# Rework of the GLA query-key buffers and the shared `pair` tile, the attention query-norm matmuls, and the order of the opening norm and gate-rank phase

A Trainium2 kernel in raw Bass, reviewed for correctness before it was run.

## The reference

~~~python
import jax, jax.numpy as jnp
from jax import lax
import numpy as np
D_MODEL = 2048
BATCH = 1
SEQ = 1024
DEPTH = 2
CHUNK = 64
N_A_LAYERS = DEPTH // 2
N_B_LAYERS = DEPTH - N_A_LAYERS
RMS_EPS = 1e-6
GLA_HEADS = 4
GLA_DK = (D_MODEL // 2) // GLA_HEADS
GLA_DV = D_MODEL // GLA_HEADS
GLA_QK_W = GLA_HEADS * GLA_DK
GLA_V_W = GLA_HEADS * GLA_DV
GLA_GATE_RANK = 16
GLA_TAU = 16.0
GLA_IN_W = 2 * GLA_QK_W + 2 * GLA_V_W + GLA_GATE_RANK
SWA_Q_HEADS = 32
SWA_KV_HEADS = 4
SWA_GROUP = SWA_Q_HEADS // SWA_KV_HEADS
SWA_HEAD_DIM = D_MODEL // SWA_Q_HEADS
SWA_W = SWA_Q_HEADS * SWA_HEAD_DIM
WINDOW = 128
WINDOW_CHUNKS = WINDOW // CHUNK
NEG_INF = -1e30
kernel_name = "yoco_gla_swa_sink_hybrid"
def _rms_norm(x, gain):
    xf = x.astype(jnp.float32)
    y = xf * lax.rsqrt(jnp.mean(xf * xf, axis=-1, keepdims=True) + RMS_EPS)
    return (y * gain.astype(jnp.float32)).astype(x.dtype)
def _to_chunk_heads(t, n_heads, dh):
    b, s, _ = t.shape
    return t.reshape(b, s // CHUNK, CHUNK, n_heads, dh).transpose(1, 0, 3, 2, 4)
def _gla_layer(x, norm_g, w_in, w_alpha_up, b_alpha, out_norm_g, w_out):
    b, s, _ = x.shape
    f32 = jnp.float32
    h = _rms_norm(x, norm_g)
    proj = jnp.einsum('bsd,de->bse', h, w_in)
    q, k, v, g, a_low = jnp.split(
        proj, [GLA_QK_W, 2 * GLA_QK_W, 2 * GLA_QK_W + GLA_V_W, 2 * GLA_QK_W + 2 * GLA_V_W], axis=-1)
    log_alpha = jax.nn.log_sigmoid(
        (jnp.einsum('bsr,re->bse', a_low, w_alpha_up) + b_alpha).astype(f32)) / GLA_TAU
    q = _to_chunk_heads(q.astype(f32), GLA_HEADS, GLA_DK) * (GLA_DK ** -0.5)
    k = _to_chunk_heads(k.astype(f32), GLA_HEADS, GLA_DK)
    v = _to_chunk_heads(v.astype(f32), GLA_HEADS, GLA_DV)
    la = _to_chunk_heads(log_alpha, GLA_HEADS, GLA_DK)
    cum = jnp.cumsum(la, axis=3)
    total = cum[:, :, :, -1:, :]
    k_dec = k * jnp.exp(total - cum)
    chunk_decay = jnp.exp(total[:, :, :, 0, :])
    def step(state, inp):
        qc, kc, vc, dc = inp
        state = dc[..., None] * state + jnp.einsum('bhck,bhcv->bhkv', kc, vc)
        return state, jnp.einsum('bhck,bhkv->bhcv', qc, state)
    init = jnp.zeros((b, GLA_HEADS, GLA_DK, GLA_DV), f32)
    _, o = lax.scan(step, init, (q, k_dec, v, chunk_decay))
    o = o.transpose(1, 0, 3, 2, 4).reshape(b, s, GLA_HEADS, GLA_DV)
    o = _rms_norm(o, out_norm_g).reshape(b, s, GLA_V_W)
    o = o * jax.nn.silu(g.astype(f32))
    return x + jnp.einsum('bse,ed->bsd', o.astype(x.dtype), w_out)
def _shared_kv(x, kv_norm_g, w_kv, k_norm_g):
    b, s, _ = x.shape
    n = s // CHUNK
    h = _rms_norm(x, kv_norm_g)
    kv = jnp.einsum('bsd,de->bse', h, w_kv)
    k, v = jnp.split(kv, 2, axis=-1)
    k = _rms_norm(k.reshape(b, s, SWA_KV_HEADS, SWA_HEAD_DIM), k_norm_g).astype(jnp.float32)
    v = v.reshape(b, s, SWA_KV_HEADS, SWA_HEAD_DIM).astype(jnp.float32)
    kc = k.reshape(b, n, CHUNK, SWA_KV_HEADS, SWA_HEAD_DIM)
    vc = v.reshape(b, n, CHUNK, SWA_KV_HEADS, SWA_HEAD_DIM)
    pad = lambda t, w: jnp.pad(t, ((0, 0), (w, 0), (0, 0), (0, 0), (0, 0)))[:, :n]
    offs = list(range(WINDOW_CHUNKS - 1, -1, -1))
    k_win = jnp.concatenate([pad(kc, w) for w in offs], axis=2)
    v_win = jnp.concatenate([pad(vc, w) for w in offs], axis=2)
    key_off = jnp.repeat(jnp.arange(WINDOW_CHUNKS - 1, -1, -1), CHUNK)
    valid = jnp.arange(n)[:, None] >= key_off[None, :]
    return k_win, v_win, valid
def _swa_layer(x, norm_g, w_in, q_norm_g, sinks, w_out, k_win, v_win, valid):
    b, s, _ = x.shape
    n = s // CHUNK
    f32 = jnp.float32
    h = _rms_norm(x, norm_g)
    proj = jnp.einsum('bsd,de->bse', h, w_in)
    q, g = jnp.split(proj, [SWA_W], axis=-1)
    q = _rms_norm(q.reshape(b, s, SWA_Q_HEADS, SWA_HEAD_DIM), q_norm_g).astype(f32)
    q = q.reshape(b, n, CHUNK, SWA_KV_HEADS, SWA_GROUP, SWA_HEAD_DIM)
    scores = jnp.einsum('bnckgd,bnwkd->bnkgcw', q, k_win) * (SWA_HEAD_DIM ** -0.5)
    scores = jnp.where(valid[None, :, None, None, None, :], scores, NEG_INF)
    sink = sinks.astype(f32).reshape(SWA_KV_HEADS, SWA_GROUP)[None, None, :, :, None, None]
    m = jnp.maximum(jnp.max(scores, axis=-1, keepdims=True), sink)
    e = jnp.exp(scores - m)
    probs = e / (jnp.sum(e, axis=-1, keepdims=True) + jnp.exp(sink - m))
    o = jnp.einsum('bnkgcw,bnwkd->bnckgd', probs, v_win).reshape(b, s, SWA_W)
    o = o * jax.nn.silu(g.astype(f32))
    return x + jnp.einsum('bse,ed->bsd', o.astype(x.dtype), w_out)
def setup_inputs(seed: int = 0) -> dict:
    key = jax.random.key(seed)
    ks = jax.random.split(key, 16)
    nrm = lambda k, shape, scale: jax.random.normal(k, shape, jnp.float32) * scale
    gain = lambda k, shape: 1.0 + 0.05 * jax.random.normal(k, shape, jnp.float32)
    return {
        "x": nrm(ks[0], (BATCH, SEQ, D_MODEL), 1.0),
        "a_norm": gain(ks[1], (N_A_LAYERS, D_MODEL)),
        "a_w_in": nrm(ks[2], (N_A_LAYERS, D_MODEL, GLA_IN_W), D_MODEL ** -0.5),
        "a_w_alpha_up": nrm(ks[3], (N_A_LAYERS, GLA_GATE_RANK, GLA_QK_W), GLA_GATE_RANK ** -0.5),
        "a_b_alpha": nrm(ks[4], (N_A_LAYERS, GLA_QK_W), 0.1),
        "a_out_norm": gain(ks[5], (N_A_LAYERS, GLA_DV)),
        "a_w_out": nrm(ks[6], (N_A_LAYERS, GLA_V_W, D_MODEL), GLA_V_W ** -0.5),
        "kv_norm": gain(ks[7], (D_MODEL,)),
        "w_kv": nrm(ks[8], (D_MODEL, 2 * SWA_KV_HEADS * SWA_HEAD_DIM), D_MODEL ** -0.5),
        "k_norm": gain(ks[9], (SWA_HEAD_DIM,)),
        "b_norm": gain(ks[10], (N_B_LAYERS, D_MODEL)),
        "b_w_in": nrm(ks[11], (N_B_LAYERS, D_MODEL, 2 * SWA_W), D_MODEL ** -0.5),
        "b_q_norm": gain(ks[12], (N_B_LAYERS, SWA_HEAD_DIM)),
        "b_sinks": nrm(ks[13], (N_B_LAYERS, SWA_Q_HEADS), 0.5),
        "b_w_out": nrm(ks[14], (N_B_LAYERS, SWA_W, D_MODEL), SWA_W ** -0.5),
    }
def reference(x, a_norm, a_w_in, a_w_alpha_up, a_b_alpha, a_out_norm, a_w_out,
              kv_norm, w_kv, k_norm, b_norm, b_w_in, b_q_norm, b_sinks, b_w_out):
    h = x
    k_win = v_win = valid = None
    for layer in range(DEPTH):
        if layer < N_A_LAYERS:
            h = _gla_layer(h, a_norm[layer], a_w_in[layer], a_w_alpha_up[layer],
                           a_b_alpha[layer], a_out_norm[layer], a_w_out[layer])
        else:
            if layer == N_A_LAYERS:
                k_win, v_win, valid = _shared_kv(h, kv_norm, w_kv, k_norm)
            j = layer - N_A_LAYERS
            h = _swa_layer(h, b_norm[j], b_w_in[j], b_q_norm[j], b_sinks[j], b_w_out[j],
                           k_win, v_win, valid)
    return h
_drawn_inputs = setup_inputs
def setup_inputs(seed=0):
    import zlib
    import numpy as np
    out = dict(_drawn_inputs(seed))
    spreads = {}
    factors = {'kv_norm': 8.0, 'k_norm': 8.0, 'b_norm': 8.0, 'b_q_norm': 8.0, 'b_sinks': 8.0}
    for name, (base, spread) in spreads.items():
        noise = np.random.default_rng([zlib.crc32(name.encode()), seed]).standard_normal(out[name].shape)
        drawn = base * np.exp(spread * noise) if base else spread * noise
        out[name] = __import__('jax').numpy.asarray(drawn.astype(out[name].dtype))
    for name, factor in factors.items():
        out[name] = (out[name] * factor).astype(out[name].dtype)
    return out
~~~

## The kernel before

This version passed the check below.

Parts that the change does not touch are left out, as marked.

~~~python
import concourse.bass as bass
from concourse import mybir
from contextlib import ExitStack
F32 = mybir.dt.float32
F32R = mybir.dt.float32r
ALU = mybir.AluOpType
ACT = mybir.ActivationFunctionType
AX = mybir.AxisListType
def trunk_kernel(nc, x, a_norm, a_w_in, a_w_alpha_up, a_b_alpha, a_out_norm, a_w_out,
                 kv_norm, w_kv, k_norm, b_norm, b_w_in, b_q_norm, b_sinks, b_w_out, out):
    P = 128
    SEQ, D = x.shape[1], x.shape[2]
    KT = D // P
    ST = SEQ // P
    HALF = 512
    NH = SEQ // HALF
    UK, BC = 4, 256
    NU = KT // UK
    CT = BC // P
    CHUNK = 64
    GH, DK, DV = 4, 256, 512
    RANK = a_w_alpha_up.shape[1]
    TAU = 16.0
    HD = 64
    KVH = 4
    QCT = 4
    EPS = 1e-6
    NQ, NK_, NV_, NG_ = GH * DK // BC, GH * DK // BC, GH * DV // BC, GH * DV // BC
# ... lines 29 to 36 left out
    END = OB0 + D // BC
    def scratch(name, shape):
        return nc.dram_tensor(name, shape, F32).ap()
# ... lines 40 to 52 left out
    with ctx:
        def sb(name, shape, dt=F32):
            return ctx.enter_context(nc.sbuf_tensor(name, shape, dt))
        def sem(name):
            return ctx.enter_context(nc.semaphore(name))
        XH = sb("XH", [P, KT, SEQ], F32R)
        XL = sb("XL", [P, KT, SEQ], F32R)
        WRAW = sb("WRAW", [P, NU, UK, BC])
        WHI = sb("WHI", [P, 2, UK, BC], F32R)
        WLO = sb("WLO", [P, 2, UK, BC], F32R)
        RSTD = sb("RSTD", [P, SEQ])
        WORK = sb("WORK", [P, 10240])
# ... lines 65 to 67 left out
        NR = 3 * KT + DV // P + GH * DK // P + 2
# ... lines 69 to 79 left out
        XB = (4, 5, 6, 0)
# ... lines 81 to 87 left out
        PS = ctx.enter_context(nc.psum_tensor("PS", [P, 8, 512], F32))
        NX = 5
# ... lines 90 to 99 left out
        sqsum = WORK[:, 8192:9216]
        state = WORK[:, 0:4096].rearrange("p (h i v) -> p h i v", h=GH, i=2)
        gq = WORK[:, 4096:5120].rearrange("p (h i s) -> p h i s", h=GH, i=2)
        gk = WORK[:, 5120:6144].rearrange("p (h k) -> p h k", h=GH)
        gv = WORK[:, 6144:8192].rearrange("p (h v) -> p h v", h=GH)
        gg = WORK[:, 8192:9216].rearrange("p (n i s) -> p n i s", n=2, i=4)
        gkt = WORK[:, 9216:10240].rearrange("p (h i s) -> p h i s", h=GH, i=2)
        spare = WRAW[:, 0].rearrange("p k c -> p (k c)")
        onrm, ogate = spare[:, 0:512], spare[:, 512:1024]
        qs = RSTD[:, 0:512].rearrange("p (n i s) -> p n i s", n=2, i=2)
        q1 = RSTD[:, 512:768].rearrange("p (n i s) -> p n i s", n=2, i=2)
        qk = RSTD[:, 768:1024].rearrange("p (n s) -> p n s", n=2)
        aq = [WORK[:, at:at + 2048].rearrange("p (t c x) -> p t c x", t=ST, c=2) for at in (2048, 4096)]
        ae = WORK[:, 6144:7168].rearrange("p (n g k) -> p n g k", n=2, g=4)
        apt = WORK[:, 7168:7680].rearrange("p (g r) -> p g r", g=4)
        aq2 = WORK[:, 7680:8192].rearrange("p (n c x) -> p n c x", n=2, c=2)
        ak = WORK[:, 8192:9216]
        av = WORK[:, 9216:10240].rearrange("p (c t d) -> p c t d", c=2, t=ST)
        v_pe = sem("v_pe")
        v_ok = sem("v_ok")
        consts_in = sem("consts_in")
        zeroed = sem("zeroed")
        x_in = [sem(f"x_in{i}") for i in range(NX)]
        x_tr = sem("x_tr")
        x_hi = sem("x_hi")
# ... lines 125 to 156 left out
        l_dve = sem("l_dve")
        l_cum = sem("l_cum")
        l_exp = sem("l_exp")
        l_ok = sem("l_ok")
        res_in = sem("res_in")
        sum_ok = sem("sum_ok")
        rel_in = [sem(f"rel_in{i}") for i in range(2)]
        r_hi = sem("r_hi")
        r_lo = sem("r_lo")
        g_init = sem("g_init")
        qkv_in = [sem(f"qkv_in{i}") for i in range(GH)]
        gg_in = [sem(f"gg_in{i}") for i in range(2)]
        kt_st = sem("kt_st")
        k2_ok = sem("k2_ok")
        gs_ok = sem("gs_ok")
        qk_pe = sem("qk_pe")
        qk_ok = sem("qk_ok")
        kv_pe = sem("kv_pe")
        st_up = sem("st_up")
        o_pe = sem("o_pe")
        o_ss = sem("o_ss")
        o_rt = sem("o_rt")
# ... lines 179 to 204 left out
        NCONST = 11
        LEAD = 4
        def gla_item(t, h, back, heads=GH):
            if back > h:
                t, h = t - 1, h + heads
# ... lines 210 to 236 left out
        def _(sp):
            def load_w(w, nb, b, first=False):
                for u in range(NU):
                    load_unit(w, nb, b, u, first)
            def load_unit(w, nb, b, u, first=False):
                if not first:
                    sp.wait_ge(w_lo, (nb - 1) * NU + u + 1)
# ... lines 244 to 259 left out
            def load_x(t):
                if t >= NX:
                    sp.wait_ge(x_sq, t - NX + 1)
                sp.dma_start(xin[:, t % NX], x2d[t * P:(t + 1) * P, :]).then_inc(x_in[t % NX], 16)
            load_x(0)
            load_x(1)
# ... lines 266 to 319 left out
            def load_head(t, h):
                if not isinstance(t, int):
                    sp.wait_ge(o_pe, 4 * t + h - 3)
                tile = bass.ds(t * P, P)
                for dst, src in ((gq, qa_s), (gkt, kt_s)):
                    sp.dma_start(dst[:, h], src[h * DK:(h + 1) * DK, tile].rearrange("(i p) s -> p i s", p=P)
                                 ).then_inc(qkv_in[h], 16)
                sp.dma_start(gk[:, h], ka_s[tile, h * DK:(h + 1) * DK]).then_inc(qkv_in[h], 16)
                sp.dma_start(gv[:, h], va_s[tile, h * DV:(h + 1) * DV]).then_inc(qkv_in[h], 16)
            def load_gate(t, h):
                if not isinstance(t, int) or h >= 2:
                    sp.wait_ge(o_gt, 4 * t + h - 1)
                sp.dma_start(gg[:, h % 2], ga_s[h * DV:(h + 1) * DV, bass.ds(t * P, P)]
                             .rearrange("(i p) s -> p i s", p=P)).then_inc(gg_in[h % 2], 16)
            sp.wait_ge(kt_st, 16 * GH)
            sp.wait_ge(stored, 16 * (OA0 - 2))
            for h in range(GH):
# ... lines 337 to 345 left out
            for h in range(2):
                load_gate(*gla_item(ST, h, 2))
            def load_res(src, nb, b, first, work_free=None):
                if first:
                    sp.wait_ge(*work_free)
# ... lines 351 to 355 left out
            with sp.Fori(OA0 + 1, KV0) as nb:
                load_w(wa_out_w, nb, nb - OA0)
                load_res(xT_s, nb, nb - OA0, False)
                store_T(x1_s, nb - 1, nb - (1 + OA0))
            def reload_tiles(src, base, loads, w, nb):
                sp.wait_ge(stored, 16 * (nb - 1))
                for kt in range(KT - 2):
                    if kt >= 2:
                        sp.wait_ge(r_lo, base + kt - 1)
                    sp.dma_start(reload_[:, kt % 2], src[kt * P:(kt + 1) * P, :]).then_inc(rel_in[kt % 2], 16)
                    if kt in loads:
# ... lines 367 to 442 left out
            store_T(ob_s, OB0 - 1, D // BC - 1)
            load_res(x1_s, OB0, 0, True, (out_ready, OB0))
            with sp.Fori(OB0 + 1, END) as nb:
                load_w(wb_out_w, nb, nb - OB0)
                load_res(x1_s, nb, nb - OB0, False)
                store_N(out2d, nb - 1, nb - (1 + OB0))
            store_N(out2d, END - 1, D // BC - 1)
            sp.wait_ge(stored, 16 * END)
        @block.gpsimd
        def _(pool):
            nc.gpsimd.memset(ident[:, :], 0.0).then_inc(zeroed, 1)
            nc.gpsimd.memset(ones[:, :], 1.0).then_inc(zeroed, 1)
            nc.gpsimd.memset(pair[:, :], 1.0).then_inc(zeroed, 1)
            nc.gpsimd.memset(eps_t[:, :], EPS).then_inc(zeroed, 1)
            nc.gpsimd.memset(mhalf[:, :], -0.5).then_inc(zeroed, 1)
            pool.wait_ge(zeroed, 5)
            nc.gpsimd.affine_select(out=ident[:, :], in_=ident[:, :], compare_op=ALU.not_equal, fill=1.0, base=0,
                                    pattern=[[-1, P]], channel_multiplier=1).then_inc(zeroed, 1)
            nc.gpsimd.affine_select(out=pair[:, 64:128], in_=pair[:, 64:128], compare_op=ALU.is_ge, fill=0.0,
                                    base=-64, pattern=[[0, 64]], channel_multiplier=1).then_inc(zeroed, 1)
            nc.gpsimd.affine_select(out=pair[:, 0:64], in_=pair[:, 0:64], compare_op=ALU.is_ge, fill=0.0,
                                    base=63, pattern=[[0, 64]], channel_multiplier=-1).then_inc(zeroed, 1)
            pool.wait_ge(x_lo, 4 * ST)
            pool.wait_ge(x_sq, ST)
            for kt in range(KT):
                if kt >= 4:
                    pool.wait_ge(x_st[kt % 4], 16 * (kt // 4))
                nc.gpsimd.tensor_tensor(xsum[:, kt % 4], XH[:, kt, :].bitcast(F32), XL[:, kt, :].bitcast(F32), ALU.add
                                        ).then_inc(x_sum, 1)
            for h in range(GH):
                pool.wait_ge(acc_free, 4 * (KA0 + h) + 8)
                pool.wait_ge(l_log, 6 * h + 6)
                for i in range(CT):
                    src, dst = (b[:, i].rearrange("p (t c s) -> p t c s", c=2, s=CHUNK) for b in (stageT, bufA))
                    d1 = dc[:, 2 * h + i, :].rearrange("p (t c) -> p t c", c=2)[:, :, 1]
                    nc.gpsimd.tensor_tensor(dst[:, :, 0], src[:, :, 0],
# ... lines 479 to 481 left out
            def scale_q(t, h):
                pool.wait_ge(qkv_in[h], 64 * t + 64)
                if not (isinstance(t, int) and 4 * t + h < 2):
                    pool.wait_ge(o_pe, 4 * t + h - 1)
                tile = bass.ds(t, 1)
                q = gq[:, h].rearrange("p i (c s) -> p i c s", c=2)
                d = dcum[:, 2 * h:2 * h + 2, tile, :].rearrange("p n o c -> p n (o c)")
                nc.gpsimd.tensor_tensor(qs[:, h % 2].rearrange("p i (c s) -> p i c s", c=2), q,
                                        d.unsqueeze(3).to_broadcast([P, 2, 2, CHUNK]), ALU.mult)
                d1 = dc[:, 2 * h:2 * h + 2, :].rearrange("p n (t c) -> p n t c", c=2)[:, :, tile, 1]
                nc.gpsimd.tensor_tensor(q1[:, h % 2], q[:, :, 1], d1.to_broadcast([P, 2, CHUNK]), ALU.mult
                                        ).then_inc(gs_ok, 1)
            pool.wait_ge(g_init, 3)
            for h in range(GH):
                scale_q(0, h)
            with pool.Fori(1, ST) as t:
                for h in range(GH):
                    scale_q(t, h)
            pool.wait_ge(o_lo, 4 * ST)
            nc.gpsimd.memset(sqsum, 0.0).then_inc(sum_ok, 1)
            with pool.Fori(OA0, KV0) as nb:
                for i in range(CT):
                    if i == 0:
                        pool.wait_ge(sq_done, nb - OA0 + 1)
                    pool.wait_ge(sum_ok, (nb - OA0) * 2 + i + 1)
                    nc.gpsimd.tensor_tensor(sqsum, sqsum, bufB[:, i], ALU.add).then_inc(sum_ok, 1)
            def squares(h, e, t, n):
                pool.wait_ge(q_in[e], 16 * h + 16)
                q = aq[e][:, t]
                nc.gpsimd.tensor_tensor(aq2[:, n_par(t)], q, q, ALU.mult).then_inc(a_q2, 1)
            def n_par(t):
                return t % 2
            def att_pool(h, e, s):
                last = item(h, e, s, 1)
                if last:
                    _, _, t, n = last
                    pool.wait_ge(a_rc, n + 1)
                    if t == 0:
                        pool.wait_ge(a_ez, zeros_of(last))
                    nc.gpsimd.tensor_tensor(ae[:, t % 2], ae[:, t % 2],
                                            st2[:, t % 2, 7].unsqueeze(2).to_broadcast([P, 4, P]),
                                            ALU.mult).then_inc(a_pr, 1)
                now = item(h, e, s, 0)
                if now:
                    _, _, t, n = now
                    pool.wait_ge(a_ms, n + 1)
                    nc.gpsimd.tensor_tensor(st2[:, t % 2, 1], st2[:, t % 2, 0], mhalf[:, :], ALU.pow
                                            ).then_inc(a_rq, 1)
                    if t == 0:
                        if not (isinstance(n, int) and n < 2):
                            pool.wait_ge(a_tr, n - 1)
                        one = ones[:, :].rearrange("p (a k) -> p a k", a=2)
                        nc.gpsimd.tensor_tensor(ae[:, 0].rearrange("p (a c) k -> p a c k", a=2)[:, :, 0, 0:CHUNK],
# ... lines 535 to 538 left out
            def zeros_of(it):
                return 2 * it[0] + it[1] + 1
            pool.wait_ge(out_ready, QB0 + 1)
            pool.wait_ge(stored, 16 * (KV0 + 1))
            nc.gpsimd.memset(av[0:64, 0, 0], 0.0).then_inc(a_vz, 1)
            squares(0, 0, 0, 0)
            for s in range(4, 8):
# ... lines 546 to 554 left out
        def _(act):
            def split_hi(nb, u, gain):
# ... lines 557 to 565 left out
                if gain is None:
                    nc.scalar.copy(WHI[:, u % 2], WRAW[:, u]).then_inc(w_hi, 1)
                    return
                for k in range(UK):
# ... lines 570 to 583 left out
            def square(nb, k):
                act.wait_ge(acc_free, 4 * nb + 8)
                nc.scalar.activation(bufB, stageT, ACT.Square).then_inc(sq_done, 1)
            def roots(nb, k):
                for j in range(4):
                    act.wait_ge(n_ready, 4 * k + j + 1)
                    last = nc.scalar.activation(bufA[:, j // 2, (j % 2) * HALF:(j % 2 + 1) * HALF], PS[:, 4 + j, :],
                                                ACT.Sqrt, scale=1.0 / HD, bias=eps_t[:, 0:1])
                last.then_inc(n_root, 1)
            def silu(nb, k):
                act.wait_ge(acc_free, 4 * nb + 8)
                nc.scalar.activation(stageT, stageT, ACT.Silu).then_inc(out_ready, 1)
            act.wait_ge(zeroed, 8)
            for t in range(ST):
                for q in range(4):
                    i = 4 * t + q
                    act.wait_ge(x_tr, i + 1)
                    nc.scalar.copy(XH[:, 4 * q:4 * q + 4, t * P:(t + 1) * P],
                                   PS[:, XB[i % 4], :].rearrange("p (k s) -> p k s", k=4)).then_inc(x_hi, 1)
                nc.scalar.activation(xin[:, t % NX], xin[:, t % NX], ACT.Square,
                                     accum_out=ssq[:, t:t + 1]).then_inc(x_sq, 1)
                if t == 2:
                    act.wait_ge(wa_sc, 3)
                    for i, w in enumerate(wcat):
                        nc.scalar.copy(w[:, :, 0:RANK], wa[:, 8 * i:8 * i + 8, :]).then_inc(wa_hi, 1)
                if t == ST - 2:
                    splits(0, g_a, 0)
            act.wait_ge(ss_pe, 1)
            for j in range(NH):
                nc.scalar.activation(RSTD[:, j * HALF:(j + 1) * HALF], PS[:, 4 + 2 * j, :], ACT.Sqrt,
                                     scale=1.0 / D, bias=eps_t[:, 0:1]).then_inc(ms_rt, 1)
            act.wait_ge(al_pe, 1)
            splits(0, g_a, 1, 2, 3)
            splits(1, g_a, 0)
            with act.Fori(1, KA0) as nb:
                splits(nb, g_a, 1, 2, 3)
                splits(nb + 1, g_a, 0)
            for nb in range(KA0, VA0):
# ... lines 622 to 629 left out
                for i in range(2):
                    act.wait_ge(l_log, 6 * h + i + 1)
                    nc.scalar.activation(bufA[:, i], bufA[:, i], ACT.Ln, bias=ones[:, 0:1]).then_inc(l_log, 1)
                splits(nb, g_a, 3)
                for i in range(2):
# ... lines 635 to 655 left out
                splits(nb, g_a, 1, 2, 3)
                splits(nb + 1, g_a, 0)
                silu(nb, nb - GA0)
            splits(OA0 - 1, g_a, 1, 2, 3)
            splits(OA0, g_o, 0)
            silu(OA0 - 1, NG_ - 1)
            def gla_qk(t, h):
                n = 4 * t + h
                act.wait_ge(qk_pe, n + 1)
                if not (isinstance(n, int) and n < 2):
                    act.wait_ge(o_pe, n - 1)
                nc.scalar.copy(qk[0:64, h % 2, :], PS[0:64, 7, 0:P])
                nc.scalar.copy(qk[64:128, h % 2, CHUNK:P], PS[64:128, 7, CHUNK:P]).then_inc(qk_ok, 1)
            def gla_out(t, h):
                n = 4 * t + h
                act.wait_ge(o_pe, n + 1)
                if not isinstance(n, int) or n >= 1:
                    act.wait_ge(o_tr, n)
                nc.scalar.activation(onrm, PS[:, 4 + h % 2, :], ACT.Square,
                                     accum_out=st1[:, h:h + 1]).then_inc(o_ss, 1)
                act.wait_ge(o_ss, n + 1)
                nc.scalar.activation(st1[:, h:h + 1], st1[:, h:h + 1], ACT.Sqrt, scale=1.0 / DV,
# ... lines 678 to 686 left out
            def gla_act(t, h):
                for stage, back in ((gla_hi, 3), (gla_qk, 0), (gla_out, 1)):
                    it = gla_item(t, h, back)
                    if it:
                        stage(*it)
            act.wait_ge(g_init, 3)
            gla_steps(act, gla_act, 3)
            with act.Fori(OA0, KV0 - 1) as nb:
# ... lines 695 to 698 left out
                act.wait_ge(sq_done, nb - (OA0 - 1))
                nc.scalar.copy(eps_t[:, 0:1], eps_t[:, 0:1]).then_inc(out_ready, 1)
            nb = KV0 - 1
            def tiles_hi(base, nb, kts):
                for kt in kts:
                    if kt // UK < NU - 1:
# ... lines 705 to 707 left out
                    if kt < KT - 2:
                        act.wait_ge(rel_in[kt % 2], (112 if base else 0) + 16 * (kt // 2 + 1))
                        src = reload_[:, kt % 2]
                    else:
                        src = stageT[:, kt % 2]
                    nc.scalar.copy(XH[:, kt, :], src).then_inc(r_hi, 1)
            splits(nb, g_o, 1, 2)
            tiles_hi(0, nb, range(0, 4))
# ... lines 716 to 721 left out
            act.wait_ge(sq_done, nb - (OA0 - 1))
            nc.scalar.copy(eps_t[:, 0:1], eps_t[:, 0:1]).then_inc(out_ready, 1)
            splits(KV0, g_kv, 1)
            tiles_hi(0, nb, range(10, 16))
# ... lines 726 to 744 left out
            def att_act(h, e, s):
# ... lines 746 to 752 left out
                if it:
                    _, _, t, n = it
                    act.wait_ge(a_tr, n + 1)
                    if not (isinstance(n, int) and n == 0):
                        act.wait_ge(a_pv, n)
                    nc.scalar.copy(apt, PS[:, 6, :].rearrange("p (g r) -> p g r", g=4)).then_inc(a_cp, 1)
                it = item(h, e, s, 0)
                if it:
# ... lines 761 to 811 left out
        def _(dve):
# ... lines 813 to 860 left out
            def constants():
                dve.wait_ge(v_pe, 2)
                nc.vector.tensor_copy(vcols[:, :], PS[:, 1, 0:NR]).then_inc(v_ok, 1)
                for half in range(2):
                    rows = slice(half * HD, (half + 1) * HD)
                    heads = PS[rows, 1, 256:256 + KVH * 8].rearrange("p (b i a) -> p i b a", i=2, a=2)[:, half]
                    nc.vector.tensor_copy(sinks[rows].rearrange("p b (a c) -> p b a c", a=2),
                                          heads.unsqueeze(3).to_broadcast([HD, D // BC, 2, 2])).then_inc(v_ok, 1)
                dve.wait_ge(v_ok, 3)
                nc.vector.tensor_tensor(wa[:, :, :], wa[:, :, :], g_a.unsqueeze(2).to_broadcast([P, KT, RANK]),
                                        ALU.mult).then_inc(wa_sc, 1)
                nc.vector.tensor_scalar(nsinks[:, :, :], sinks[:, :, :], -1.0, None, ALU.mult).then_inc(wa_sc, 1)
                nc.vector.scalar_tensor_tensor(kgain[:, 0:1], vcols[:, NR - 2:NR - 1], HD ** -0.5,
                                               vcols[:, NR - 1:NR], ALU.mult, ALU.mult).then_inc(wa_sc, 1)
            for i in range(4 * ST):
                t, q = i // 4, i % 4
# ... lines 877 to 886 left out
                nc.vector.tensor_tensor(XL[dst], PS[:, XB[i % 4], :].rearrange("p (k s) -> p k s", k=4),
                                        XH[dst].bitcast(F32), ALU.subtract).then_inc(x_lo, 1)
            splits(0, g_a, 0)
            splits(0, g_a, 1)
# ... lines 891 to 894 left out
            dve.wait_ge(rstd_ok, NH)
            dve.wait_ge(al_pe, 1)
            nc.vector.memset(wup, 0.0).then_inc(al_ok, 1)
            for j in range(NH):
# ... lines 899 to 910 left out
            for nb in range(KA0, VA0):
# ... lines 912 to 923 left out
                for i in range(2):
                    z, e = bufB[:, i], bufA[:, i]
                    nc.vector.scalar_tensor_tensor(e, z, -1.0, z, ALU.mult, ALU.min).then_inc(l_abs, 1)
                splits(nb, g_a, 2)
                for i in range(2):
# ... lines 929 to 944 left out
                for i in range(2):
                    z = bufB[:, i]
                    dve.wait_ge(l_exp, 2 * h + i + 1)
                    nc.vector.tensor_tensor(z, z, RSTD[:, :], ALU.mult).then_inc(l_ok, 1)
                splits(nb + 1, g_a, 0)
                dve.wait_ge(l_ok, 2 * h + 2)
                if h > 0:
                    dve.wait_ge(kt_st, 16 * h)
                evac(nb, factor=bufB)
            dve.wait_ge(kt_st, 16 * GH)
            with dve.Fori(VA0, GA0) as nb:
                splits(nb, g_a, 1, 2, 3)
                splits(nb + 1, g_a, 0)
                evac(nb)
            with dve.Fori(GA0, OA0 - 1) as nb:
                splits(nb, g_a, 1, 2, 3)
                splits(nb + 1, g_a, 0)
                evac(nb)
            splits(OA0 - 1, g_a, 1, 2, 3)
            splits(OA0, g_o, 0)
            evac(OA0 - 1)
            dve.wait_ge(acc_free, 4 * OA0 + 4)
            nc.vector.memset(qk[64:128, :, 0:CHUNK], 0.0).then_inc(g_init, 1)
            dt = dc[:, :, :].rearrange("p n (t c) -> p n t c", c=2)
            nc.vector.tensor_copy(dcum[:, :, :, 0], dt[:, :, :, 0]).then_inc(g_init, 1)
            nc.vector.tensor_tensor(dcum[:, :, :, 1], dt[:, :, :, 0], dt[:, :, :, 1], ALU.mult).then_inc(g_init, 1)
            dve.wait_ge(g_init, 3)
            def gla_update(t, h):
                n = 4 * t + h
                dve.wait_ge(kv_pe, n + 1)
                first = isinstance(t, int) and t == 0
                if first and h == 0:
                    dve.wait_ge(stored, 16 * OA0)
                if not first:
                    dve.wait_ge(o_pe, n + 1)
                    dve.wait_ge(st_up, n - 3)
                for k in range(2):
# ... lines 982 to 992 left out
            def gla_gate(t, h):
# ... lines 994 to 998 left out
                nc.vector.tensor_tensor(ogate, PS[:, 6, :], gg[:, h % 2].rearrange("p i s -> p (i s)"),
                                        ALU.mult).then_inc(o_gt, 1)
            def gla_lo(t, h):
                n = 4 * t + h
# ... lines 1003 to 1015 left out
            with dve.Fori(OA0, KV0 - 1) as nb:
                splits(nb, g_o, 1, 2, 3)
                splits(nb + 1, g_o, 0)
                evac_res(nb, nb - OA0)
            def tiles_lo(base, kts):
                for kt in kts:
                    dve.wait_ge(r_hi, base + kt + 1)
                    src = reload_[:, kt % 2] if kt < KT - 2 else stageT[:, kt % 2]
                    nc.vector.tensor_tensor(XL[:, kt, :], src, XH[:, kt, :].bitcast(F32), ALU.subtract
# ... lines 1025 to 1064 left out
            def maximum(h, e, s):
                it = item(h, e, s, 0)
                if not it:
                    return
                hh, ee, t, n = it
                i = t % 2
                m, rq, mx, mr, nm, sd = (st2[:, i, k] for k in range(6))
                dve.wait_ge(a_pe, n + 1)
                if not (isinstance(n, int) and n < 2):
                    dve.wait_ge(a_pr, n - 1)
                nc.vector.tensor_scalar(m.rearrange("p (a c) -> p a c", a=2), PS[:, 4:6, 256:258], 1.0 / HD, EPS,
                                        ALU.mult, ALU.add).then_inc(a_ms, 1)
                sc = PS[:, 4:6, 0:256].rearrange("p a (c k) -> p a c k", c=2)
                if t == 0:
                    for c in range(2):
                        last = nc.vector.tensor_reduce(mx.rearrange("p (a c) -> p a c", a=2)[:, :, c],
                                                       sc[:, :, c, CHUNK * (1 - c):], AX.X, ALU.max)
                else:
                    last = nc.vector.tensor_reduce(mx.rearrange("p (a c) -> p a c", a=2), sc, AX.X, ALU.max)
                last.then_inc(a_mx, 1)
                dve.wait_ge(a_mx, 3 * n + 1)
                dve.wait_ge(a_rq, n + 1)
                nc.vector.tensor_tensor(mr, mx, rq, ALU.mult).then_inc(a_mx, 1)
                dve.wait_ge(a_mx, 3 * n + 2)
                b = bass.ds(2 * hh + ee, 1)
                nc.vector.scalar_tensor_tensor(nm, mr, -1.0, nsinks[:, b].rearrange("p o g -> p (o g)"),
                                               ALU.mult, ALU.min).then_inc(a_mx, 1)
                dve.wait_ge(a_mx, 3 * n + 3)
                nc.vector.tensor_tensor(sd, nm, sinks[:, b].rearrange("p o g -> p (o g)"), ALU.add).then_inc(a_nm, 1)
# ... lines 1094 to 1096 left out
            def gate(nb, b, e):
# ... lines 1098 to 1103 left out
                last.then_inc(out_ready, 1)
            def g_block(nb, h, e, first=False, last=False):
                for u in range(NU):
                    denominator(h, e, 2 * u)
# ... lines 1108 to 1148 left out
        def _(pe):
# ... lines 1150 to 1172 left out
            def transposes(nb, tb, src=stageT):
                pe.wait_ge(acc_free, 4 * nb + 8)
                for g in range(4):
                    for s in range(2):
                        for ct in range(CT):
                            st = 2 * g + s
                            last = nc.tensor.transpose(PS[:, 4 + g, (2 * s + ct) * P:(2 * s + ct + 1) * P],
                                                       src[:, ct, st * P:(st + 1) * P], ident[:, :])
                    last.then_inc(t_ready, 1)
            def head_sums(k, sq_count):
                pe.wait_ge(sq_done, sq_count)
                for j in range(4):
                    nc.tensor.matmul(PS[:, 4 + j, :], pair[:, :],
                                     bufB[:, j // NH, (j % NH) * HALF:(j % NH + 1) * HALF],
                                     start=True, stop=True).then_inc(n_ready, 1)
            pe.wait_ge(zeroed, 8)
            def gate_rank(j):
                pe.wait_ge(x_lo, 16 * (j + 1))
                cols = slice(j * HALF, (j + 1) * HALF)
                for kt in range(KT):
                    w = wcat[kt // 8][:, kt % 8, :]
                    nc.tensor.matmul(PS[:, 7 - 2 * j, :], w, XH[:, kt, cols], start=kt == 0, stop=False)
                    last = nc.tensor.matmul(PS[:, 7 - 2 * j, :], w, XL[:, kt, cols], start=False, stop=kt == KT - 1)
                return last
            for t in range(ST):
                for q in range(4):
                    i = 4 * t + q
                    pe.wait_ge(x_in[t % NX], 16 * (t // NX + 1))
                    if i >= 4:
                        pe.wait_ge(x_lo, i - 3)
                    for k in range(4):
                        last = nc.tensor.transpose(PS[:, XB[i % 4], k * P:(k + 1) * P],
                                                   xin[:, t % NX, (4 * q + k) * P:(4 * q + k + 1) * P], ident[:, :])
                    last.then_inc(x_tr, 1)
                if t == 1:
                    pe.wait_ge(consts_in, 16 * NCONST)
                    nc.tensor.transpose(PS[:, 1, 0:NR], vrows[:, :], ident[0:NR, 0:NR]).then_inc(v_pe, 1)
                    nc.tensor.matmul(PS[:, 1, 256:256 + KVH * 8], ones[0:1, :], srow[:, :], start=True, stop=True
                                     ).then_inc(v_pe, 1)
                if t == 5:
                    pe.wait_ge(wa_lo, 1)
                    gate_rank(0)
            pe.wait_ge(x_lo, 4 * ST)
            for t in range(ST):
                pe.wait_ge(x_sq, t + 1)
                last = nc.tensor.matmul(PS[:, 4 + 2 * (t // 4), (t % 4) * P:(t % 4 + 1) * P],
                                        ssq[:, t:t + 1].to_broadcast([P, P]), ident[:, :], start=True, stop=True)
            last.then_inc(ss_pe, 1)
            gate_rank(1).then_inc(al_pe, 1)
            pe.wait_ge(v_ok, 3)
            with pe.Fori(0, KA0) as nb:
                units(nb, 0, 1, 2, 3)
            def logits(h):
                pe.wait_ge(up_in, 32 * (h + 1))
                if h == 0:
                    pe.wait_ge(al_ok, 2)
                else:
                    pe.wait_ge(l_add, h)
                if h > 1:
# ... lines 1232 to 1249 left out
            units(VA0, 0)
            pe.wait_ge(k2_ok, GH)
            transposes(VA0 - 1, 3, bufA)
            units(VA0, 1, 2, 3)
# ... lines 1254 to 1256 left out
                units(nb, 1, 2, 3)
            with pe.Fori(GA0 + 1, OA0) as nb:
                units(nb, 0, 1, 2, 3)
            def gla_qk(t, h):
                n = 4 * t + h
                pe.wait_ge(qkv_in[h], 64 * t + 64)
                pe.wait_ge(gs_ok, n + 1)
                if not (isinstance(n, int) and n == 0):
                    pe.wait_ge(qk_ok, n)
                c0, c1 = slice(0, CHUNK), slice(CHUNK, P)
                for keys, rows in ((c0, c0), (c0, c1), (c1, c1)):
                    for k in range(2):
                        q = q1[:, h % 2, k] if (keys, rows) == (c0, c1) else gq[:, h, k, rows]
                        last = nc.tensor.matmul(PS[keys, 7, rows], gkt[:, h, k, keys], q, start=k == 0, stop=k == 1)
                last.then_inc(qk_pe, 1)
            def gla_o(t, h):
                n = 4 * t + h
                first = isinstance(t, int) and t == 0
                pe.wait_ge(qk_ok, n + 1)
                if not first:
                    pe.wait_ge(st_up, n - 3)
                if not (isinstance(n, int) and n < 2):
                    pe.wait_ge(o_nm, n - 1)
                for k in range(0 if first else 2):
                    nc.tensor.matmul(PS[:, 4 + h % 2, :], qs[:, h % 2, k], state[:, h, k], start=k == 0, stop=False)
                nc.tensor.matmul(PS[:, 4 + h % 2, :], qk[:, h % 2], gv[:, h, :], start=first, stop=True
                                 ).then_inc(o_pe, 1)
            def gla_kv(t, h):
                n = 4 * t + h
                if isinstance(n, int) and n < 2:
                    pe.wait_ge(acc_free, 4 * OA0 + 4)
                else:
                    pe.wait_ge(st_up, n - 1)
                for k in range(2):
                    last = nc.tensor.matmul(PS[:, 2 * (h % 2) + k, :], gk[:, h, k * P:(k + 1) * P], gv[:, h, :],
                                            start=True, stop=True)
                last.then_inc(kv_pe, 1)
            def gla_tr(t, h):
# ... lines 1295 to 1328 left out
            def att_pe(h, e, s):
                it = item(h, e, s, 0)
                if it:
# ... lines 1332 to 1336 left out
                    pe.wait_ge(a_q2, n + 1)
                    if not (isinstance(n, int) and n == 0):
                        pe.wait_ge(a_ex, n)
                    for a in range(2):
                        rows = slice(a * HD, (a + 1) * HD)
                        for c in range(2):
                            x, lo = 2 * t + c, (CHUNK if t == 0 and c == 0 else 0)
                            nc.tensor.matmul(PS[:, 4 + a, c * P + lo:(c + 1) * P], aq[ee][rows, t, c],
                                             ak[rows, (x - 1) * CHUNK + lo:(x + 1) * CHUNK], start=True, stop=True)
                            last = nc.tensor.matmul(PS[:, 4 + a, 256 + c:257 + c], aq2[rows, t % 2, c],
                                                    ones[rows, 0:1], start=True, stop=True)
                    last.then_inc(a_pe, 1)
                it = item(h, e, s, 3)
                if it:
                    hh, _, t, n = it
                    pe.wait_ge(a_cp, n + 1)
                    pe.wait_ge(va_in[0], 48 * hh + 48)
                    if t == 0:
                        pe.wait_ge(a_vz, 1)
                    if t >= 4:
                        pe.wait_ge(va_in[1], 32 * hh + 32)
                    if not (isinstance(n, int) and n == 0):
                        pe.wait_ge(a_oc, n)
                    for a in range(2):
# ... lines 1361 to 1392 left out
_INS = ['x', 'a_norm', 'a_w_in', 'a_w_alpha_up', 'a_b_alpha', 'a_out_norm', 'a_w_out', 'kv_norm', 'w_kv', 'k_norm',
        'b_norm', 'b_w_in', 'b_q_norm', 'b_sinks', 'b_w_out']
def kernel(**inputs):
# ... lines 1396 to 1401 left out
    for name in _INS:
        a = _np.ascontiguousarray(inputs[name])
        arrays[f"in_{name}_dram"] = a
        args.append(nc.dram_tensor(f"in_{name}_dram", a.shape, _mybir.dt.from_np(a.dtype), kind="ExternalInput").ap())
    shape = _np.asarray(inputs['x']).shape
    args.append(nc.dram_tensor("out_0_dram", shape, _mybir.dt.float32, kind="ExternalOutput").ap())
# ... lines 1408 to 1411 left out
~~~

## The change

The change shortens the TensorE instruction stream. GPSIMD builds a combined query `qc`, so the intra-tile score needs two matmul groups instead of three. The score copy `qk` moves into the `pair` tile, which is rebuilt as a block mask after the scan, and that same mask lets attention sum squared queries for both head halves in one matmul per chunk. In the opening phase, one ScalarE square and the first weight split move behind the last x copies, and `gate_rank(1)` runs before the sum-of-squares matmuls.

~~~diff
--- before.py
+++ after.py
@@ -106,10 +106,10 @@
         gkt = WORK[:, 9216:10240].rearrange("p (h i s) -> p h i s", h=GH, i=2)
         spare = WRAW[:, 0].rearrange("p k c -> p (k c)")
         onrm, ogate = spare[:, 0:512], spare[:, 512:1024]
         qs = RSTD[:, 0:512].rearrange("p (n i s) -> p n i s", n=2, i=2)
-        q1 = RSTD[:, 512:768].rearrange("p (n i s) -> p n i s", n=2, i=2)
-        qk = RSTD[:, 768:1024].rearrange("p (n s) -> p n s", n=2)
+        qc = RSTD[:, 512:1024].rearrange("p (n i s) -> p n i s", n=2, i=2)
+        qk = pair
         aq = [WORK[:, at:at + 2048].rearrange("p (t c x) -> p t c x", t=ST, c=2) for at in (2048, 4096)]
         ae = WORK[:, 6144:7168].rearrange("p (n g k) -> p n g k", n=2, g=4)
         apt = WORK[:, 7168:7680].rearrange("p (g r) -> p g r", g=4)
         aq2 = WORK[:, 7680:8192].rearrange("p (n c x) -> p n c x", n=2, c=2)
@@ -162,8 +162,9 @@
         sum_ok = sem("sum_ok")
         rel_in = [sem(f"rel_in{i}") for i in range(2)]
         r_hi = sem("r_hi")
         r_lo = sem("r_lo")
+        pair_ok = sem("pair_ok")
         g_init = sem("g_init")
         qkv_in = [sem(f"qkv_in{i}") for i in range(GH)]
         gg_in = [sem(f"gg_in{i}") for i in range(2)]
         kt_st = sem("kt_st")
@@ -451,18 +452,13 @@
         @block.gpsimd
         def _(pool):
             nc.gpsimd.memset(ident[:, :], 0.0).then_inc(zeroed, 1)
             nc.gpsimd.memset(ones[:, :], 1.0).then_inc(zeroed, 1)
-            nc.gpsimd.memset(pair[:, :], 1.0).then_inc(zeroed, 1)
             nc.gpsimd.memset(eps_t[:, :], EPS).then_inc(zeroed, 1)
             nc.gpsimd.memset(mhalf[:, :], -0.5).then_inc(zeroed, 1)
-            pool.wait_ge(zeroed, 5)
+            pool.wait_ge(zeroed, 4)
             nc.gpsimd.affine_select(out=ident[:, :], in_=ident[:, :], compare_op=ALU.not_equal, fill=1.0, base=0,
                                     pattern=[[-1, P]], channel_multiplier=1).then_inc(zeroed, 1)
-            nc.gpsimd.affine_select(out=pair[:, 64:128], in_=pair[:, 64:128], compare_op=ALU.is_ge, fill=0.0,
-                                    base=-64, pattern=[[0, 64]], channel_multiplier=1).then_inc(zeroed, 1)
-            nc.gpsimd.affine_select(out=pair[:, 0:64], in_=pair[:, 0:64], compare_op=ALU.is_ge, fill=0.0,
-                                    base=63, pattern=[[0, 64]], channel_multiplier=-1).then_inc(zeroed, 1)
             pool.wait_ge(x_lo, 4 * ST)
             pool.wait_ge(x_sq, ST)
             for kt in range(KT):
                 if kt >= 4:
@@ -488,16 +484,25 @@
                 d = dcum[:, 2 * h:2 * h + 2, tile, :].rearrange("p n o c -> p n (o c)")
                 nc.gpsimd.tensor_tensor(qs[:, h % 2].rearrange("p i (c s) -> p i c s", c=2), q,
                                         d.unsqueeze(3).to_broadcast([P, 2, 2, CHUNK]), ALU.mult)
                 d1 = dc[:, 2 * h:2 * h + 2, :].rearrange("p n (t c) -> p n t c", c=2)[:, :, tile, 1]
-                nc.gpsimd.tensor_tensor(q1[:, h % 2], q[:, :, 1], d1.to_broadcast([P, 2, CHUNK]), ALU.mult
+                out = qc[:, h % 2].rearrange("p i (c s) -> p i c s", c=2)
+                nc.gpsimd.tensor_copy(out[:, :, 0], q[:, :, 0])
+                nc.gpsimd.tensor_tensor(out[:, :, 1], q[:, :, 1], d1.to_broadcast([P, 2, CHUNK]), ALU.mult
                                         ).then_inc(gs_ok, 1)
             pool.wait_ge(g_init, 3)
             for h in range(GH):
                 scale_q(0, h)
             with pool.Fori(1, ST) as t:
                 for h in range(GH):
                     scale_q(t, h)
+            pool.wait_ge(o_pe, GH * ST)
+            nc.gpsimd.memset(pair[:, :], 1.0).then_inc(pair_ok, 1)
+            pool.wait_ge(pair_ok, 1)
+            nc.gpsimd.affine_select(out=pair[:, 64:128], in_=pair[:, 64:128], compare_op=ALU.is_ge, fill=0.0,
+                                    base=-64, pattern=[[0, 64]], channel_multiplier=1).then_inc(pair_ok, 1)
+            nc.gpsimd.affine_select(out=pair[:, 0:64], in_=pair[:, 0:64], compare_op=ALU.is_ge, fill=0.0,
+                                    base=63, pattern=[[0, 64]], channel_multiplier=-1).then_inc(pair_ok, 1)
             pool.wait_ge(o_lo, 4 * ST)
             nc.gpsimd.memset(sqsum, 0.0).then_inc(sum_ok, 1)
             with pool.Fori(OA0, KV0) as nb:
                 for i in range(CT):
@@ -592,23 +597,23 @@
                 last.then_inc(n_root, 1)
             def silu(nb, k):
                 act.wait_ge(acc_free, 4 * nb + 8)
                 nc.scalar.activation(stageT, stageT, ACT.Silu).then_inc(out_ready, 1)
-            act.wait_ge(zeroed, 8)
+            act.wait_ge(zeroed, 5)
             for t in range(ST):
                 for q in range(4):
                     i = 4 * t + q
                     act.wait_ge(x_tr, i + 1)
                     nc.scalar.copy(XH[:, 4 * q:4 * q + 4, t * P:(t + 1) * P],
                                    PS[:, XB[i % 4], :].rearrange("p (k s) -> p k s", k=4)).then_inc(x_hi, 1)
-                nc.scalar.activation(xin[:, t % NX], xin[:, t % NX], ACT.Square,
-                                     accum_out=ssq[:, t:t + 1]).then_inc(x_sq, 1)
+                for ts in (() if t == ST - 2 else (t - 1, t) if t == ST - 1 else (t,)):
+                    nc.scalar.activation(xin[:, ts % NX], xin[:, ts % NX], ACT.Square,
+                                         accum_out=ssq[:, ts:ts + 1]).then_inc(x_sq, 1)
                 if t == 2:
                     act.wait_ge(wa_sc, 3)
                     for i, w in enumerate(wcat):
                         nc.scalar.copy(w[:, :, 0:RANK], wa[:, 8 * i:8 * i + 8, :]).then_inc(wa_hi, 1)
-                if t == ST - 2:
-                    splits(0, g_a, 0)
+            splits(0, g_a, 0)
             act.wait_ge(ss_pe, 1)
             for j in range(NH):
                 nc.scalar.activation(RSTD[:, j * HALF:(j + 1) * HALF], PS[:, 4 + 2 * j, :], ACT.Sqrt,
                                      scale=1.0 / D, bias=eps_t[:, 0:1]).then_inc(ms_rt, 1)
@@ -661,12 +666,12 @@
             silu(OA0 - 1, NG_ - 1)
             def gla_qk(t, h):
                 n = 4 * t + h
                 act.wait_ge(qk_pe, n + 1)
-                if not (isinstance(n, int) and n < 2):
-                    act.wait_ge(o_pe, n - 1)
-                nc.scalar.copy(qk[0:64, h % 2, :], PS[0:64, 7, 0:P])
-                nc.scalar.copy(qk[64:128, h % 2, CHUNK:P], PS[64:128, 7, CHUNK:P]).then_inc(qk_ok, 1)
+                if not (isinstance(n, int) and n == 0):
+                    act.wait_ge(o_pe, n)
+                nc.scalar.copy(qk[0:64, :], PS[0:64, 7, 0:P])
+                nc.scalar.copy(qk[64:128, CHUNK:P], PS[64:128, 7, CHUNK:P]).then_inc(qk_ok, 1)
             def gla_out(t, h):
                 n = 4 * t + h
                 act.wait_ge(o_pe, n + 1)
                 if not isinstance(n, int) or n >= 1:
@@ -963,9 +968,9 @@
             splits(OA0 - 1, g_a, 1, 2, 3)
             splits(OA0, g_o, 0)
             evac(OA0 - 1)
             dve.wait_ge(acc_free, 4 * OA0 + 4)
-            nc.vector.memset(qk[64:128, :, 0:CHUNK], 0.0).then_inc(g_init, 1)
+            nc.vector.memset(qk[64:128, 0:CHUNK], 0.0).then_inc(g_init, 1)
             dt = dc[:, :, :].rearrange("p n (t c) -> p n t c", c=2)
             nc.vector.tensor_copy(dcum[:, :, :, 0], dt[:, :, :, 0]).then_inc(g_init, 1)
             nc.vector.tensor_tensor(dcum[:, :, :, 1], dt[:, :, :, 0], dt[:, :, :, 1], ALU.mult).then_inc(g_init, 1)
             dve.wait_ge(g_init, 3)
@@ -1071,9 +1076,10 @@
                 m, rq, mx, mr, nm, sd = (st2[:, i, k] for k in range(6))
                 dve.wait_ge(a_pe, n + 1)
                 if not (isinstance(n, int) and n < 2):
                     dve.wait_ge(a_pr, n - 1)
-                nc.vector.tensor_scalar(m.rearrange("p (a c) -> p a c", a=2), PS[:, 4:6, 256:258], 1.0 / HD, EPS,
+                nc.vector.tensor_scalar(m.rearrange("p (a c) -> p c a", a=2),
+                                        PS[:, 5, 256:260].rearrange("p (c a) -> p c a", c=2), 1.0 / HD, EPS,
                                         ALU.mult, ALU.add).then_inc(a_ms, 1)
                 sc = PS[:, 4:6, 0:256].rearrange("p a (c k) -> p a c k", c=2)
                 if t == 0:
                     for c in range(2):
@@ -1180,13 +1186,14 @@
                                                        src[:, ct, st * P:(st + 1) * P], ident[:, :])
                     last.then_inc(t_ready, 1)
             def head_sums(k, sq_count):
                 pe.wait_ge(sq_done, sq_count)
+                pe.wait_ge(pair_ok, 3)
                 for j in range(4):
                     nc.tensor.matmul(PS[:, 4 + j, :], pair[:, :],
                                      bufB[:, j // NH, (j % NH) * HALF:(j % NH + 1) * HALF],
                                      start=True, stop=True).then_inc(n_ready, 1)
-            pe.wait_ge(zeroed, 8)
+            pe.wait_ge(zeroed, 5)
             def gate_rank(j):
                 pe.wait_ge(x_lo, 16 * (j + 1))
                 cols = slice(j * HALF, (j + 1) * HALF)
                 for kt in range(KT):
@@ -1211,15 +1218,14 @@
                                      ).then_inc(v_pe, 1)
                 if t == 5:
                     pe.wait_ge(wa_lo, 1)
                     gate_rank(0)
-            pe.wait_ge(x_lo, 4 * ST)
+            gate_rank(1).then_inc(al_pe, 1)
             for t in range(ST):
                 pe.wait_ge(x_sq, t + 1)
                 last = nc.tensor.matmul(PS[:, 4 + 2 * (t // 4), (t % 4) * P:(t % 4 + 1) * P],
                                         ssq[:, t:t + 1].to_broadcast([P, P]), ident[:, :], start=True, stop=True)
             last.then_inc(ss_pe, 1)
-            gate_rank(1).then_inc(al_pe, 1)
             pe.wait_ge(v_ok, 3)
             with pe.Fori(0, KA0) as nb:
                 units(nb, 0, 1, 2, 3)
             def logits(h):
@@ -1262,13 +1268,14 @@
                 pe.wait_ge(qkv_in[h], 64 * t + 64)
                 pe.wait_ge(gs_ok, n + 1)
                 if not (isinstance(n, int) and n == 0):
                     pe.wait_ge(qk_ok, n)
-                c0, c1 = slice(0, CHUNK), slice(CHUNK, P)
-                for keys, rows in ((c0, c0), (c0, c1), (c1, c1)):
-                    for k in range(2):
-                        q = q1[:, h % 2, k] if (keys, rows) == (c0, c1) else gq[:, h, k, rows]
-                        last = nc.tensor.matmul(PS[keys, 7, rows], gkt[:, h, k, keys], q, start=k == 0, stop=k == 1)
+                for k in range(2):
+                    nc.tensor.matmul(PS[0:CHUNK, 7, 0:P], gkt[:, h, k, 0:CHUNK], qc[:, h % 2, k],
+                                     start=k == 0, stop=k == 1)
+                for k in range(2):
+                    last = nc.tensor.matmul(PS[CHUNK:P, 7, CHUNK:P], gkt[:, h, k, CHUNK:P], gq[:, h, k, CHUNK:P],
+                                            start=k == 0, stop=k == 1)
                 last.then_inc(qk_pe, 1)
             def gla_o(t, h):
                 n = 4 * t + h
                 first = isinstance(t, int) and t == 0
@@ -1278,9 +1285,9 @@
                 if not (isinstance(n, int) and n < 2):
                     pe.wait_ge(o_nm, n - 1)
                 for k in range(0 if first else 2):
                     nc.tensor.matmul(PS[:, 4 + h % 2, :], qs[:, h % 2, k], state[:, h, k], start=k == 0, stop=False)
-                nc.tensor.matmul(PS[:, 4 + h % 2, :], qk[:, h % 2], gv[:, h, :], start=first, stop=True
+                nc.tensor.matmul(PS[:, 4 + h % 2, :], qk[:, :], gv[:, h, :], start=first, stop=True
                                  ).then_inc(o_pe, 1)
             def gla_kv(t, h):
                 n = 4 * t + h
                 if isinstance(n, int) and n < 2:
@@ -1342,10 +1349,11 @@
                         for c in range(2):
                             x, lo = 2 * t + c, (CHUNK if t == 0 and c == 0 else 0)
                             nc.tensor.matmul(PS[:, 4 + a, c * P + lo:(c + 1) * P], aq[ee][rows, t, c],
                                              ak[rows, (x - 1) * CHUNK + lo:(x + 1) * CHUNK], start=True, stop=True)
-                            last = nc.tensor.matmul(PS[:, 4 + a, 256 + c:257 + c], aq2[rows, t % 2, c],
-                                                    ones[rows, 0:1], start=True, stop=True)
+                    for c in range(2):
+                        last = nc.tensor.matmul(PS[:, 5, 256 + 2 * c:258 + 2 * c], aq2[:, t % 2, c],
+                                                pair[:, 0:P:HD], start=True, stop=True)
                     last.then_inc(a_pe, 1)
                 it = item(h, e, s, 3)
                 if it:
                     hh, _, t, n = it
~~~

## The check

The check is the build for the chip, then a run in the instruction-level simulator with its race detector on. The run must end, and the outputs must be finite and agree with the reference within bounds. The ways it can end:

A. it passes
B. a data race: two accesses to the same memory (SBUF, PSUM or DRAM) that nothing orders, a PSUM bank conflict among them
C. a semaphore race: a wait that different increments can meet, or an increment or clear that is not ordered with a wait and can change what the wait sees
D. deadlock or hang: instructions wait on each other for ever, whether the build finds the cycle, the simulator stops, or the run times out
E. NaN or inf turns up in an output or on the way
F. wrong values: finite, but they differ from the reference by more than the check allows
G. a read of memory that was never written or still holds another tile's data, or an access out of bounds
H. the build refuses the kernel: no space, an operand or instruction that the hardware rules do not allow, or a check of the builder such as low-precision accumulation
I. the chip stops the program with an error

## The review, before the run

**Place of least trust: `qk = pair`, now one buffer instead of two.** ScalarE writes `qk` for item n after `act.wait_ge(o_pe, n)`. That count means `gla_o(n-1)`, the last reader, has finished. TensorE reads after `qk_ok >= n+1`. The zero block `qk[64:128, 0:CHUNK]` comes from VectorE before `g_init` reaches 3, and ScalarE never overwrites it.

**Deadlock from the tighter wait.**
- The PE stage order is partly hidden, but the old code bounds it. `scale_q(n)` needs `o_pe >= n-1`, and PE `gla_qk(n)` needs `gs_ok >= n+1`. So `gla_o(n-2)` already precedes `gla_qk(n)` in PE order.
- The new dependency is ACT `gla_qk(n)` on PE `gla_o(n-1)`. What needs ACT `gla_qk(n)` is PE `gla_qk(n+1)` and `gla_o(n)`, and both come after `gla_o(n-1)`.
- The next ACT stage, `gla_out(n-1)`, already waited for `o_pe >= n`, so later ACT work gains no new dependency. No cycle is found.

**Rebuild of `pair`.**
- GPSIMD waits for `o_pe >= GH * ST` = 32, exactly the number of `gla_o` calls, so the last `qk` reader is done. The last ACT write is ordered through `qk_ok`.
- The memset raises `pair_ok` to 1. GPSIMD waits for that, and two selects on disjoint columns bring it to 3.
- `head_sums` waits for 3. Attention needs the normalised keys, so its PE reads follow that wait in the same queue.

**`zeroed` count.** There are four memsets and one select, which makes 5. GPSIMD waits for 4, and ACT and PE wait for 5. A hidden wait for 8 would hang, but none is visible.

**`qc` in `RSTD[:, 512:1024]`.**
- The first GPSIMD write follows `g_init >= 3`, which VectorE raises after its last `evac` and the `acc_free` wait. This is the protection `qs` already had.
- Slot reuse waits for `o_pe >= n-1`. `gla_o(n-2)` follows `gla_qk(n-2)` through `qk_pe` and `qk_ok`.
- The copy carries no increment, but `gs_ok` sits on the later GPSIMD op, as it did for `qs`.
- Local `out` shadows the kernel argument only inside `scale_q`.

**Score algebra.** Key rows 0:64 see raw q in columns 0:64 and q·d1 in 64:128. Key rows 64:128 see raw q in 64:128. These are the same three blocks as before. The two bank 7 groups lie in different quadrants, each with its own start and stop.

**Opening phase.**
- `gate_rank(1)` waits for `x_lo >= 32`, so all x transposes in banks 4, 5, 6 and 0 have been read. It writes bank 5; the sum-of-squares matmuls write banks 4 and 6.
- `al_pe` no longer implies `ss_pe`. ACT waits for both, and VectorE waits for `rstd_ok` as well, which follows the square roots.
- Squares still run in order 0..7. The loads of x tiles 5, 6 and 7 need `x_sq` at 1, 2 and 3, so deferring tile 6 blocks nothing. GPSIMD still waits for all 8 before reusing the area.
- VectorE's first split already ran after its x loop, so moving ACT's split is harmless.

**Attention sums.**
- `pair[:, 0:P:HD]` selects columns 0 and 64, the masks of the two halves. Output column `256 + 2c + a` is read as `(c a)` and stored into `m` as `(a c)`, matching `mx`.
- The other half contributes exact zeros.
- The contraction uses all 128 rows, so it overlaps the preceding row tiles and cannot run as a separate row tile beside them.
- The Trainium skill's PSUM page says `first_mm` clears bits, not data, so the scores in bank 5 survive; the old code relied on this too.
- `a_pe` is on the last matmul, and reuse waits for `a_ex`, which follows the read of `m`.

**Build.** The strided fp32 moving operand, the permuted `m` view and the shapes look legal. SBUF use does not grow, and one semaphore is added.

Chances: A 88%, B 3%, C 1%, D 3%, E 1%, F 1%, G 1%, H 2%, I 0%.

Forecast: A

## The result

The version passed the check.

## Which parts matter

Each of these was run through the same check:

- the change without its part at lines 603 to 668 (from `nc.scalar.activation(xin[:, t % NX], xin[:, t % NX], ACT.Square,`) of the kernel before: was refused by the build ("IndexError: too many indices for AP: access pattern is 2-dimensional, but 3 were indexed /   line 698, in _: gla_steps(act, gla_act, 3) /   line 216, in gla_steps: step(0, h)")

## Why

The whole version passed. The one ablation shown left out the lines 603 to 668 part and was refused with "IndexError: too many indices for AP: access pattern is 2-dimensional, but 3 were indexed". `qk = pair` has two dimensions, while the old ScalarE copies index `qk[0:64, h % 2, :]`. That shows that the two-dimensional `qk` needs the new ScalarE copies. The part left out also holds the moved square and weight split, about which the refusal says nothing. The build stops before any semaphore is tested, so what follows is read from the code.

**One `qk` instead of two.** TensorE reads `qk[:, :]` in `gla_o`, and ScalarE overwrites it in `gla_qk`.
- ScalarE's `act.wait_ge(o_pe, n)` lets item n write only after `gla_o` of items 0 to n-1. TensorE's `pe.wait_ge(qk_ok, n + 1)` orders the read after the write.
- Keeping the old `n - 1` would have dropped that order. ScalarE could then write while `gla_o(n-1)` still reads, a race, unless the TensorE stage order, which is left out, already puts `gla_o(n-1)` before `gla_qk(n)` (not run).
- The lower left block is zeroed by VectorE before `g_init` reaches 3. ScalarE waits for that count and never writes the block.

**The tighter wait and deadlock.**
- The waiter is ScalarE `gla_qk(n)`, and the holder is TensorE `gla_o(n-1)`.
- On GPSIMD, `scale_q(n+1)` waits for `o_pe` at n, and TensorE `gla_qk(n+1)` waits for its `gs_ok`. So `gla_o(n-1)` already had to stand before `gla_qk(n+1)` on TensorE in the version that passed.
- `gla_o(n-1)` needs `qk_ok` at n, which the earlier ScalarE `gla_qk(n-1)` gives. It also needs `o_nm` at n-2. If that rests on ScalarE `gla_out(n-3)`, the stage table, with back 1, runs it two steps before `gla_qk(n)`.
- The increments of `o_nm` and `st_up` are left out above. For them the pass is the evidence.

**`pair` written late.** GPSIMD waits for `o_pe` at `GH * ST` = 32, one per `gla_o`, so no `qk` reader remains. The memset and two selects bring `pair_ok` to 3, and `head_sums` waits for 3. Attention has no wait of its own on `pair_ok`; an earlier `head_sums` in the TensorE queue would cover it, but those calls are left out. Taken alone, a wait for 1 would admit an all-ones mask or a race with the selects (not run).

**`zeroed`.** Four memsets and one select give 5. A wait left at 8 could never be met. `pool.wait_ge(zeroed, 5)` would have stood before the select that supplies the fifth count. Either would hang (not run).

**Query-norm sums.** Columns 0 and 64 of `pair` are the two half masks, so column `256 + 2c + a` holds the sum for half a, chunk c. The read splits as `(c a)` and `m` as `(a c)`, both viewed as c, a. Both dimensions are 2, so an unchanged `"p (a c) -> p a c"` would have built and swapped two sums (not run). `squares` writes all 128 rows, so a zero in the mask never meets unwritten data. Bank 5's scores are complete single-matmul groups, so the later `start=True` disturbs no open sum.

**`qc`.** Two slots of 256 columns fill `RSTD[:, 512:1024]` exactly. The wait for `o_pe` at n-1 implies, through `qk_ok` and `qk_pe`, that `gla_qk(n-2)` has finished with the slot.

**Opening phase.** `gate_rank(1)` waits for `x_lo` at 32, which replaces the removed wait. It writes bank 5; the sum-of-squares matmuls follow into banks 4 and 6. Loads of x tiles 5 to 7 need `x_sq` only at 1, 2 and 3.

The evidence does not settle whether the kernel got faster, nor which of these waits has slack.

## On a chip

The simulator pass leaves open whether, on a chip, the full-row sum matmul into bank 5 can overlap the score matmul from rows 64 to 127 that writes the same bank. The Trainium skill's page "PSUM — Partial Sum Buffer" reports collisions and silently wrong sums for different row tiles of one tiling mode writing one bank and quadrant, but it does not cover a full-row matmul behind a half-row one. No chip run is shown.

## The review in hindsight

The forecast was right. The deciding step was taking the single `qk` buffer first, reading `o_pe` at n as the end of `gla_o(n-1)`, and then using the existing GPSIMD wait in `scale_q` to bound a TensorE order that is partly left out. Counting `zeroed` to 5, `o_pe` to 32 and `pair_ok` to 3 covered hangs from a miscounted wait and the reuse of the mask tile.

There are two real gaps. The cycle check listed what needs ScalarE `gla_qk(n)`, but did not follow the waits inside the holder, `gla_o(n-1)`. Its shown `o_nm` wait, taken with the ScalarE stage table, would have strengthened "No cycle is found". The claim that the full-row matmul "cannot run as a separate row tile beside them" rested only on the contraction using all 128 rows, and a simulator pass does not prove it for a chip.

The review also did not remark that the new `qk` needs the new ScalarE copies. The 2-D `qk` with the old three-index copies is a build error, which is what the partial run showed.

## What to carry to other kernels

When a double buffer becomes a single one, check that the writer's wait on the reader moves up by one item, then follow the waits inside that reader, and those ahead of it on its engine, to see that none needs the writer's current item. When a tile loses a dimension, check every place that indexes it: the run with one part left out failed at build for exactly that. When producers of a counting semaphore are removed or moved, recount the total against every wait on it.
